# A change to a kernel

A Trainium2 kernel in Tile. Each change is traced through the code before it is run; then its result is given, and at the end why.

## The inputs

From the reference program:

~~~python
D_MODEL = 2048
BATCH = 1
SEQ = 256
DEPTH = 1
BLOCK = 128
N_BRANCH = 4
BRANCH_W = D_MODEL // 4
A_HEADS = 4
A_HD = BRANCH_W // (2 * A_HEADS)
B_WIDTH = BRANCH_W
B_BLOCKS = 8
B_CONV = 4
B_C = 8.0
C_HEADS = 4
C_HD = BRANCH_W // C_HEADS
D_HEADS = 8
D_KV = 2
D_GROUP = D_HEADS // D_KV
D_HD = BRANCH_W // D_HEADS
WINDOW = 128
D_FF = -(-8 * D_MODEL // (3 * 256)) * 256
IN_SIZES = (
    2 * A_HEADS * A_HD, 2 * A_HEADS * A_HD, 2 * A_HEADS * A_HD,
    B_WIDTH, B_WIDTH,
    C_HEADS * C_HD, C_HEADS * C_HD, C_HEADS * C_HD, C_HEADS,
    D_HEADS * D_HD, D_KV * D_HD, D_KV * D_HD,
    N_BRANCH * D_MODEL,
)
IN_COLS = sum(IN_SIZES)
RMS_EPS = 1e-6
NEG_INF = -1e30
kernel_name = 'hybrid_gated_diff_rglru_fox_swa_block'
_drawn_inputs = setup_inputs
def setup_inputs(seed: int = 0) -> dict:
    key = jax.random.key(seed)
    ks = jax.random.split(key, 26)
    f32 = jnp.float32
    def nrm(k, shape, scale):
        return jax.random.normal(k, shape, f32) * scale
    bw = B_WIDTH // B_BLOCKS
    a8 = jax.random.uniform(ks[15], (DEPTH, B_WIDTH), f32, 0.9, 0.999)
    a0 = a8 ** (1.0 / B_C)
    return {
        'x': nrm(ks[0], (BATCH, SEQ, D_MODEL), 1.0),
        'norm_mix': 1.0 + nrm(ks[1], (DEPTH, D_MODEL), 0.02),
        'w_in': nrm(ks[2], (DEPTH, D_MODEL, IN_COLS), D_MODEL ** -0.5),
        'b_gate': nrm(ks[3], (DEPTH, N_BRANCH * D_MODEL), 0.02),
        'diff_lq1': nrm(ks[4], (DEPTH, A_HD), 0.1),
        'diff_lk1': nrm(ks[5], (DEPTH, A_HD), 0.1),
        'diff_lq2': nrm(ks[6], (DEPTH, A_HD), 0.1),
        'diff_lk2': nrm(ks[7], (DEPTH, A_HD), 0.1),
        'diff_subln': 1.0 + nrm(ks[8], (DEPTH, 2 * A_HD), 0.02),
        'lru_conv_w': nrm(ks[9], (DEPTH, B_CONV, B_WIDTH), B_CONV ** -0.5),
        'lru_conv_b': nrm(ks[10], (DEPTH, B_WIDTH), 0.02),
        'lru_wa': nrm(ks[11], (DEPTH, B_BLOCKS, bw, bw), bw ** -0.5),
        'lru_ba': nrm(ks[12], (DEPTH, B_WIDTH), 0.02),
        'lru_wx': nrm(ks[13], (DEPTH, B_BLOCKS, bw, bw), bw ** -0.5),
        'lru_bx': nrm(ks[14], (DEPTH, B_WIDTH), 0.02),
        'lru_lambda': jnp.log(a0) - jnp.log1p(-a0),
        'fox_b_f': 2.0 + nrm(ks[16], (DEPTH, C_HEADS), 0.5),
        'swa_sinks': nrm(ks[17], (DEPTH, D_HEADS), 0.5),
        'w_branch': nrm(ks[18], (DEPTH, N_BRANCH, BRANCH_W, D_MODEL), BRANCH_W ** -0.5),
        'w_out': nrm(ks[19], (DEPTH, D_MODEL, D_MODEL), D_MODEL ** -0.5),
        'norm_ffn': 1.0 + nrm(ks[20], (DEPTH, D_MODEL), 0.02),
        'w_ffn_gate': nrm(ks[21], (DEPTH, D_MODEL, D_FF), D_MODEL ** -0.5),
        'w_ffn_up': nrm(ks[22], (DEPTH, D_MODEL, D_FF), D_MODEL ** -0.5),
        'w_ffn_down': nrm(ks[23], (DEPTH, D_FF, D_MODEL), D_FF ** -0.5),
        'norm_final': 1.0 + nrm(ks[24], (D_MODEL,), 0.02),
    }
def setup_inputs(seed=0):
    import zlib
    import numpy as np
    out = dict(_drawn_inputs(seed))
    spreads = {}
    factors = {'norm_mix': 2.989,
     'b_gate': 8.0,
     'diff_lk1': 4.223,
     'diff_lq2': 4.431,
     'diff_subln': 19.555,
     'lru_ba': 22.145,
     'lru_bx': 46.198,
     'swa_sinks': 44.648,
     'norm_ffn': 4.325,
     'norm_final': 22.847,
     'lru_conv_b': 4.82}
    for name, (base, spread) in spreads.items():
        noise = np.random.default_rng([zlib.crc32(name.encode()), seed]).standard_normal(out[name].shape)
        drawn = base * np.exp(spread * noise) if base else spread * noise
        out[name] = jnp.asarray(drawn.astype(out[name].dtype))
    for name, factor in factors.items():
        out[name] = (out[name] * factor).astype(out[name].dtype)
    return out
~~~

## The kernel

This version passes the check below.

~~~python
from contextlib import ExitStack
import concourse.bass as bass
import concourse.tile as tile
from concourse import mybir
from concourse.masks import make_identity
from concourse._compat import with_exitstack
F32 = mybir.dt.float32
F32R = mybir.dt.float32r
AF = mybir.ActivationFunctionType
ALU = mybir.AluOpType
AX = mybir.AxisListType
P = 128
S = 256
D = 2048
NKT = D // P
DFF = 5632
NFT = DFF // P
NEG = -1.0e30
EPS = 1.0e-6
LAM_INIT = 0.2
C_AQ, C_AK, C_AV, C_BX, C_BG, C_CQ, C_CK, C_CV, C_CF, C_GZ = (
    0, 512, 1024, 1536, 2048, 2560, 3072, 3584, 4096, 4868)
W_CF = 772
@with_exitstack
def hybrid_block_kernel(
    ctx: ExitStack,
    tc: tile.TileContext,
    x, norm_mix, w_in, b_gate, diff_lq1, diff_lk1, diff_lq2, diff_lk2, diff_subln,
    lru_conv_w, lru_conv_b, lru_wa, lru_ba, lru_wx, lru_bx, lru_lambda,
    fox_b_f, swa_sinks, w_branch, w_out, norm_ffn, w_ffn_gate, w_ffn_up, w_ffn_down,
    norm_final, out,
):
    nc = tc.nc
    x = x[0]
    out = out[0]
    w_in = w_in[0]
    w_branch = w_branch[0]
    w_out = w_out[0]
    w_fg = w_ffn_gate[0]
    w_fu = w_ffn_up[0]
    w_fd = w_ffn_down[0]
    const = ctx.enter_context(tc.tile_pool(name="const", bufs=1))
    small = ctx.enter_context(tc.tile_pool(name="small", bufs=2))
    wp = ctx.enter_context(tc.tile_pool(name="wp", bufs=4))
    uv = ctx.enter_context(tc.tile_pool(name="uv", bufs=1))
    psa = ctx.enter_context(tc.tile_pool(name="psa", bufs=2, space=bass.MemoryType.PSUM))
    psb = ctx.enter_context(tc.tile_pool(name="psb", bufs=4, space=bass.MemoryType.PSUM))
    def act(o, i, f=AF.Copy, **kw):
        return nc.scalar.activation(o, i, f, **kw)
    def tt(o, a, b, op, eng=None):
        return (eng or nc.vector).tensor_tensor(out=o, in0=a, in1=b, op=op)
    def ts(o, a, s1, s2, op0, op1=None):
        if op1 is None:
            return nc.vector.tensor_scalar(out=o, in0=a, scalar1=s1, scalar2=None, op0=op0)
        return nc.vector.tensor_scalar(out=o, in0=a, scalar1=s1, scalar2=s2, op0=op0, op1=op1)
    def stt(o, a, s, b, op0, op1, **kw):
        return nc.vector.scalar_tensor_tensor(out=o, in0=a, scalar=s, in1=b, op0=op0, op1=op1, **kw)
    def bank():
        return psb.tile([P, 512], F32, tag="ps", name="ps")
    def rd(t):
        return t.bitcast(F32)
    ident = const.tile([P, P], F32, name="ident")
    pg = const.tile([NKT, P], F32, name="pg")
    nc.scalar.dma_start(pg, norm_mix[0].rearrange("(k p) -> k p", p=P))
    make_identity(nc, ident)
    mhalf = const.tile([P, 8], F32, name="mhalf")
    nc.vector.memset(mhalf, -0.5)
    warm = const.tile([P, 8], F32, name="warm")
    act(warm, mhalf, AF.Square)
    def rsqrt(o, ms, n, scale=None):
        t = ms if scale is None else small.tile([P, n], F32, tag=f"rq_t{n}", name="rq_t")
        y = small.tile([P, n], F32, tag=f"rq_y{n}", name="rq_y")
        z = small.tile([P, n], F32, tag=f"rq_z{n}", name="rq_z")
        if scale is not None:
            ts(t, ms, scale, EPS, ALU.mult, ALU.add)
        tt(y, t, mhalf[:, :n], ALU.pow, nc.gpsimd)
        tt(z, y, y, ALU.mult)
        tt(z, z, t, ALU.mult)
        ts(z, z, -0.5, 1.5, ALU.mult, ALU.add)
        tt(o, y, z, ALU.mult)
    def log1p_series(o, e, n):
        t = small.tile([P, n], F32, tag=f"lp_t{n}", name="lp_t")
        z2 = small.tile([P, n], F32, tag=f"lp_z{n}", name="lp_z2")
        acc = small.tile([P, n], F32, tag=f"lp_a{n}", name="lp_a")
        ts(t, e, 2.0, None, ALU.add)
        nc.vector.reciprocal(t, t)
        tt(t, t, e, ALU.mult)
        tt(z2, t, t, ALU.mult)
        ts(acc, z2, 2.0 / 17.0, 2.0 / 15.0, ALU.mult, ALU.add)
        for k in (13, 11, 9, 7, 5, 3, 1):
            tt(acc, acc, z2, ALU.mult)
            ts(acc, acc, 2.0 / k, None, ALU.add)
        tt(o, acc, t, ALU.mult)
    def wpiece(src, nk, n, pin=False):
        raw = wp.tile([P, nk, n], F32, tag="raw", name="raw", bufs=5)
        nc.sync.dma_start(raw, src.rearrange("(k p) n -> p k n", p=P))
        hi = wp.tile([P, nk, n], F32R, tag="whi", name="whi")
        lo = wp.tile([P, nk, n], F32R, tag="wlo", name="wlo")
        ins = (act(hi, raw), tt(lo, raw, rd(hi), ALU.subtract))
        if pin:
            for i in ins:
                tc.keep_in_program_order(i)
        return hi, lo
    def mm3(acc, xh, xl, kt, t, wh, wl, first, last, pin=False):
        a = xh[:, kt, t * P:(t + 1) * P]
        b = xl[:, kt, t * P:(t + 1) * P]
        for x_, w_, st, sp_ in ((a, wh, first, False), (a, wl, False, False), (b, wh, False, last)):
            m = nc.tensor.matmul(acc, x_, w_, start=st, stop=sp_)
            if pin:
                tc.keep_in_program_order(m)
    later = []
    parity = [0]
    def chunk(w, xh, xl, nkt, at=4, tail=0):
        parity[0] ^= 1
        accs = [psa.tile([P, 512], F32, tag=f"acc{parity[0]}", name="acc") for _ in range(2)]
        rest = []
        for k0 in range(0, nkt, 2):
            if k0 == at:
                while later:
                    later.pop(0)()
            hi, lo = wpiece(w[k0 * P:(k0 + 2) * P, :], 2, 512)
            for j in range(2):
                kt = k0 + j
                for t in range(2):
                    if t and kt >= nkt - tail:
                        rest.append((kt, hi[:, j, :], lo[:, j, :]))
                        continue
                    mm3(accs[t], xh, xl, kt, t, hi[:, j, :], lo[:, j, :], kt == 0, kt == nkt - 1,
                        pin=kt >= nkt - tail)
        for kt, h, lo in rest:
            mm3(accs[1], xh, xl, kt, 1, h, lo, kt == 0, kt == nkt - 1, pin=True)
        return accs
    def trans_bank(nat, c0, nblk):
        pt = bank()
        for i in range(nblk):
            for t in range(2):
                nc.tensor.transpose(pt[:, i * S + t * P:i * S + (t + 1) * P],
                                    nat[:, t, (c0 + i) * P:(c0 + i + 1) * P], ident)
        return pt
    def to_T(nat, th, tl, kt0, nblk=4, c0=0, gcol=None, pin=False):
        for i in range(0, nblk, 2):
            pt = trans_bank(nat, c0 + i, 2)
            if gcol is None:
                h = th[:, kt0 + i:kt0 + i + 2, :].rearrange("p a b -> p (a b)")
                lo = tl[:, kt0 + i:kt0 + i + 2, :].rearrange("p a b -> p (a b)")
                act(h, pt)
                tt(lo, pt, rd(h), ALU.subtract)
            else:
                for j in range(2):
                    g = gcol(i + j)
                    ins = (act(th[:, kt0 + i + j, :], pt[:, j * S:(j + 1) * S], scale=g),
                           stt(tl[:, kt0 + i + j, :], pt[:, j * S:(j + 1) * S], g,
                               rd(th[:, kt0 + i + j, :]), ALU.mult, ALU.subtract))
                    if pin:
                        for m in ins:
                            tc.keep_in_program_order(m)
    y12 = ExitStack()
    yp = y12.enter_context(tc.tile_pool(name="yp", bufs=1))
    gx = ExitStack()
    gp = gx.enter_context(tc.tile_pool(name="gp", bufs=2, side="right"))
    att = ExitStack()
    ap_ = att.enter_context(tc.tile_pool(name="attn", bufs=1, side="right"))
    uth = uv.tile([P, NKT, S], F32R, tag="th", name="uth")
    utl = uv.tile([P, NKT, S], F32R, tag="tl", name="utl")
    zb = const.tile([P, 512], mybir.dt.bfloat16, name="zb")
    nc.vector.memset(zb, 0.0)
    warm_ps = bank()
    def pe_warm(n):
        for _ in range(n):
            tc.keep_in_program_order(nc.tensor.matmul(warm_ps, zb[:, :P], zb, start=True, stop=True))
    pe_warm(6)
    ptg = bank()
    nc.tensor.transpose(ptg[:, :NKT], pg, ident[:NKT, :NKT])
    gmix = const.tile([P, NKT], F32, name="gmix")
    nc.vector.tensor_copy(gmix, ptg[:, :NKT])
    ss = small.tile([P, 2, 4], F32, name="ss")
    xq_tiles = []
    accd = [psa.tile([P, 512], F32, tag=f"acc{1 - i // 2}", name="acc") for i in range(4)]
    n1 = W_CF - 512
    def x_load(kt):
        if kt % 4 == 0:
            xq_tiles.append(gp.tile([P, 2, 512], F32, tag="gate" if kt % 8 else "mixed", name="xq"))
        c0 = kt % 4 * P
        nc.sync.dma_start(xq_tiles[-1][:, :, c0:c0 + S],
                          x[:, kt * P:(kt + 2) * P].rearrange("(t p) n -> p t n", p=P))
    def x_trans(kt):
        pt = trans_bank(xq_tiles[kt // 4], kt % 4, 1)[:, :S]
        g = gmix[:, kt:kt + 1]
        tc.keep_in_program_order(act(uth[:, kt, :], pt, scale=g))
        tc.keep_in_program_order(stt(utl[:, kt, :], pt, g, rd(uth[:, kt, :]), ALU.mult, ALU.subtract))
    x_load(0)
    x_trans(0)
    pe_warm(3)
    for kt in range(NKT):
        hi, lo = wpiece(w_in[kt * P:(kt + 1) * P, C_CF:C_CF + W_CF], 1, W_CF, pin=True)
        if kt == 1:
            x_load(2)
        elif kt % 2 == 0 and 2 <= kt < NKT - 2:
            x_load(kt + 2)
        if kt < NKT - 1:
            x_trans(kt + 1)
        for t in range(2):
            mm3(accd[t][:, :n1], uth, utl, kt, t, hi[:, 0, :n1], lo[:, 0, :n1], kt == 0, kt == NKT - 1)
        for t in range(2):
            mm3(accd[2 + t], uth, utl, kt, t, hi[:, 0, n1:], lo[:, 0, n1:], kt == 0, kt == NKT - 1)
        if kt % 4 in (1, 2):
            junk = ap_.tile([P, 512], F32, tag="junk", name="junk")
            q, t = kt // 4, kt % 4 - 1
            tc.keep_in_program_order(act(junk, xq_tiles[q][:, t, :], AF.Square, accum_out=ss[:, t, q:q + 1]))
    pr = ap_.tile([P, P], F32, name="pr")
    nc.gpsimd.memset(pr, 0.0)
    nc.gpsimd.dma_start(pr[0:16, :], norm_ffn[0].rearrange("(k p) -> k p", p=P))
    nc.gpsimd.dma_start(pr[16:32, :], lru_conv_w[0].rearrange("k (j p) -> (k j) p", p=P))
    nc.gpsimd.dma_start(pr[32:36, :], lru_conv_b[0].rearrange("(j p) -> j p", p=P))
    nc.gpsimd.dma_start(pr[36:40, :], lru_ba[0].rearrange("(j p) -> j p", p=P))
    nc.gpsimd.dma_start(pr[40:44, :], lru_bx[0].rearrange("(j p) -> j p", p=P))
    nc.gpsimd.dma_start(pr[44:48, :], lru_lambda[0].rearrange("(j p) -> j p", p=P))
    nc.gpsimd.dma_start(pr[48:49, :], diff_subln)
    ptp = bank()
    nc.tensor.transpose(ptp[:, :P], pr, ident)
    prm = const.tile([P, 64], F32, name="prm")
    nc.vector.tensor_copy(prm, ptp[:, :64])
    gffn = prm[:, 0:16]
    gsub = small.tile([P, 1], F32, name="gsub", bufs=1)
    ts(gsub, prm[:, 48:49], 1.0 - LAM_INIT, None, ALU.mult)
    wab = ap_.tile([P, 4, P], F32, name="wab")
    wxb = ap_.tile([P, 4, P], F32, name="wxb")
    for wt, src in ((wab, lru_wa), (wxb, lru_wx)):
        nc.gpsimd.memset(wt, 0.0)
        v = src[0].rearrange("(j two) c d -> two c j d", two=2)
        nc.gpsimd.dma_start(wt[0:64, :, 0:64], v[0])
        nc.gpsimd.dma_start(wt[64:128, :, 64:128], v[1])
    sinks = ap_.tile([P, 8], F32, name="sinks")
    nc.gpsimd.dma_start(sinks, swa_sinks[0].partition_broadcast(P))
    foxb = ap_.tile([P, 4], F32, name="foxb")
    nc.gpsimd.dma_start(foxb, fox_b_f[0].partition_broadcast(P))
    dl = ap_.tile([P, 4, 64], F32, name="dl")
    for i, v in enumerate((diff_lq1, diff_lq2, diff_lk1, diff_lk2)):
        nc.gpsimd.dma_start(dl[:, i, :], v[0].partition_broadcast(P))
    nba = ap_.tile([P, S], F32, name="nba")
    nc.gpsimd.iota(nba, pattern=[[1, S]], base=-P, channel_multiplier=-1,
                   allow_small_or_imprecise_dtypes=True)
    nc.gpsimd.affine_select(out=nba, in_=nba, pattern=[[-1, S]], compare_op=ALU.is_ge,
                            fill=NEG, base=P, channel_multiplier=1)
    nbd = ap_.tile([P, S], F32, name="nbd")
    nc.gpsimd.affine_select(out=nbd, in_=nba, pattern=[[1, S]], compare_op=ALU.is_ge,
                            fill=NEG, base=-1, channel_multiplier=-1)
    cmask = ap_.tile([P, S], F32, name="cmask")
    nc.gpsimd.memset(cmask, 0.0)
    nc.gpsimd.affine_select(out=cmask, in_=cmask, pattern=[[-1, S]], compare_op=ALU.is_ge,
                            fill=NEG, base=P, channel_multiplier=1)
    tri = ap_.tile([P, S], F32, name="tri")
    nc.gpsimd.memset(tri, 1.0)
    nc.gpsimd.affine_select(out=tri, in_=tri, pattern=[[1, S]], compare_op=ALU.is_ge,
                            fill=0.0, base=0, channel_multiplier=-1)
    hmask = ap_.tile([P, 2], F32, name="hmask")
    nc.gpsimd.memset(hmask, 1.0)
    nc.gpsimd.affine_select(out=hmask[:, 0:1], in_=hmask[:, 0:1], pattern=[[0, 1]], compare_op=ALU.is_ge,
                            fill=0.0, base=63, channel_multiplier=-1)
    nc.gpsimd.affine_select(out=hmask[:, 1:2], in_=hmask[:, 1:2], pattern=[[0, 1]], compare_op=ALU.is_ge,
                            fill=0.0, base=-64, channel_multiplier=1)
    ms = small.tile([P, 2], F32, name="ms", bufs=1)
    nc.vector.tensor_reduce(out=ms, in_=ss, axis=AX.X, op=ALU.add)
    rstd = const.tile([P, 2], F32, name="rstd")
    rsqrt(rstd, ms, 2, 1.0 / D)
    rstd8 = const.tile([P, 2], F32, name="rstd8")
    ts(rstd8, rstd, 0.125, None, ALU.mult)
    rstdc = const.tile([P, 2], F32, name="rstdc")
    ts(rstdc, rstd, float(P) ** -0.5, None, ALU.mult)
    def evac_nat(accs, r, tag="nat"):
        t4 = ap_.tile([P, 2, 512], F32, tag=tag, name="nat4", bufs=3 if tag == "nat" else None)
        act(t4[:, 0, :], accs[0], scale=r[:, 0:1])
        ts(t4[:, 1, :], accs[1], r[:, 1:2], None, ALU.mult)
        return t4
    def t4tile(name):
        return ap_.tile([P, 4, S], F32, tag="t4", name=name, bufs=6)
    def qT_of(nat, name):
        qT = t4tile(name)
        for i in (0, 2):
            pt = trans_bank(nat, i, 2)
            act(qT[:, i:i + 2, :].rearrange("p a b -> p (a b)"), pt)
        return qT
    def y_out(yn, n, gcol=None):
        yh = yp.tile([P, 4, S], F32R, tag=f"yh{n}", name="yh")
        yl = yp.tile([P, 4, S], F32R, tag=f"yl{n}", name="yl")
        to_T(yn, yh, yl, 0, gcol=gcol)
        return yh, yl
    def softmax_T(pw, nkt):
        pt = bank()
        for i in range(2):
            for kt in range(nkt):
                nc.tensor.transpose(pt[:, (i * nkt + kt) * P:(i * nkt + kt + 1) * P],
                                    pw[:, i, kt * P:(kt + 1) * P], ident)
        wT = ap_.tile([P, 2, 2 * P], F32, tag="wT", name="wT", bufs=2)
        act(wT[:, :, :nkt * P], pt[:, :2 * nkt * P].rearrange("p (a b) -> p a b", a=2))
        return wT
    cfx = ap_.tile([P, 2, 4], F32, name="cfx")
    dqn = ap_.tile([P, 2, 512], F32, tag="nat", name="dqn", bufs=3)
    dkd = ap_.tile([P, 2, 2, 2, 64], F32, name="dkd")
    dvn = ap_.tile([P, 2, P], F32, name="dvn")
    for t in range(2):
        act(dqn[:, t, 0:256], accd[t][:, 4:260], scale=rstd8[:, t:t + 1])
        stt(cfx[:, t, :], accd[t][:, 0:4], rstd[:, t:t + 1], foxb, ALU.mult, ALU.add)
        ts(dqn[:, t, 256:512], accd[2 + t][:, 0:256], rstd8[:, t:t + 1], None, ALU.mult)
        kk = accd[2 + t][:, 256:384].rearrange("p (g d) -> p g d", g=2)
        for d2 in range(2):
            act(dkd[:, t, :, d2, :], kk, scale=rstd[:, t:t + 1])
        ts(dvn[:, t, :], accd[2 + t][:, 384:512], rstd[:, t:t + 1], None, ALU.mult)
    def branch_D():
        qT = qT_of(dqn, "dqT")
        kp = t4tile("dkp").rearrange("p (g h) s -> p g h s", g=2)
        for g in range(2):
            pt = bank()
            for t in range(2):
                nc.tensor.transpose(pt[:, t * P:(t + 1) * P],
                                    dkd[:, t, g].rearrange("p a b -> p (a b)"), ident)
            act(kp[:, g, 0, :], pt[:, :S], scale=hmask[:, 0:1])
            ts(kp[:, g, 1, :], pt[:, :S], hmask[:, 1:2], None, ALU.mult)
        nsink = ap_.tile([P, 8], F32, name="nsink")
        tc.keep_in_program_order(ts(nsink, sinks, -1.0, None, ALU.mult))
        yn = ap_.tile([P, 2, 512], F32, tag="nat", name="ynD", bufs=3)
        for qb in range(2):
            nk = (qb + 1) * P
            nkt = qb + 1
            bias = nbd if qb else nbd[:, P:S]
            py = bank()
            den = small.tile([P, 8], F32, tag="den", name="den")
            for j in range(4):
                g = j // 2
                pl = bank()
                nc.tensor.matmul(pl[:, :2 * nk], qT[:, j, qb * P:(qb + 1) * P], kp[:, g, :, 0:nk],
                                 start=True, stop=True)
                L = ap_.tile([P, 2, S], F32, tag="L", name="L", bufs=4)[:, :, :nk]
                for hf in range(2):
                    stt(L[:, hf, :], bias, 2.0 ** -(2 * j + hf + 1), pl[:, hf * nk:(hf + 1) * nk],
                        ALU.mult, ALU.add)
                nm = small.tile([P, 2], F32, tag="nm", name="nm")
                nc.vector.tensor_reduce(out=nm, in_=L, axis=AX.X, op=ALU.max, negate=True)
                tt(nm, nm, nsink[:, 2 * j:2 * j + 2], ALU.min)
                sd = small.tile([P, 2], F32, tag="sd", name="sd")
                tt(sd, sinks[:, 2 * j:2 * j + 2], nm, ALU.add)
                act(sd, sd, AF.Exp)
                sm = small.tile([P, 2], F32, tag="sm", name="sm")
                for hf in range(2):
                    act(L[:, hf, :], L[:, hf, :], AF.Exp, bias=nm[:, hf:hf + 1], accum_out=sm[:, hf:hf + 1])
                tt(den[:, 2 * j:2 * j + 2], sm, sd, ALU.add)
                wT = softmax_T(L, nkt)
                for hf in range(2):
                    for kt in range(nkt):
                        nc.tensor.matmul(py[:, (2 * j + hf) * 64:(2 * j + hf + 1) * 64],
                                         wT[:, hf, kt * P:(kt + 1) * P], dvn[:, kt, g * 64:(g + 1) * 64],
                                         start=(kt == 0), stop=(kt == nkt - 1))
            nc.vector.reciprocal(den, den)
            tt(yn[:, qb, :].rearrange("p (h d) -> p h d", h=8), py.rearrange("p (h d) -> p h d", h=8),
               den.unsqueeze(2).to_broadcast([P, 8, 64]), ALU.mult)
        return y_out(yn, 3)
    yD = branch_D()
    acc_bx = chunk(w_in[:, C_BX:C_BX + 512], uth, utl, NKT)
    bxn = evac_nat(acc_bx, rstd)
    def to_ch(nat, dst):
        for i in (0, 2):
            pt = trans_bank(nat, i, 2)
            act(dst[:, i:i + 2], pt.rearrange("p (a b) -> p a b", a=2))
    xbp = ap_.tile([P, 4, S + 3], F32, name="xbp")
    nc.gpsimd.memset(xbp[:, :, 0:3], 0.0)
    to_ch(bxn, xbp[:, :, 3:S + 3])
    xc = t4tile("xc")
    for j in range(4):
        ts(xc[:, j, :], xbp[:, j, 0:S], prm[:, 16 + j:17 + j], prm[:, 32 + j:33 + j], ALU.mult, ALU.add)
        for k in range(1, 4):
            stt(xc[:, j, :], xbp[:, j, k:k + S], prm[:, 16 + 4 * k + j:17 + 4 * k + j], xc[:, j, :],
                ALU.mult, ALU.add)
    sp = small.tile([P, 4], F32, name="sp", bufs=1)
    nl = small.tile([P, 4], F32, name="nl", bufs=1)
    lamc = prm[:, 44:48]
    ts(nl, lamc, -1.0, None, ALU.mult)
    tt(sp, nl, lamc, ALU.min)
    act(sp, sp, AF.Exp)
    log1p_series(sp, sp, 4)
    stt(sp, nl, 0.0, sp, ALU.max, ALU.add)
    nsp8 = small.tile([P, 4], F32, name="nsp8", bufs=1)
    ts(nsp8, sp, -8.0, None, ALU.mult)
    ts(sp, sp, 8.0, None, ALU.mult)
    rr = t4tile("rr")
    ii = t4tile("ii")
    for dst, wt, b0 in ((rr, wab, 36), (ii, wxb, 40)):
        for j0 in (0, 2):
            pt = bank()
            for j in (j0, j0 + 1):
                nc.tensor.matmul(pt[:, (j - j0) * S:(j - j0 + 1) * S], wt[:, j, :], xc[:, j, :],
                                 start=True, stop=True)
            for j in (j0, j0 + 1):
                act(dst[:, j, :], pt[:, (j - j0) * S:(j - j0 + 1) * S], AF.Sigmoid,
                    bias=prm[:, b0 + j:b0 + j + 1])
    aa = t4tile("aa")
    for j in range(4):
        act(aa[:, j, :], rr[:, j, :], AF.Exp, scale=nsp8[:, j:j + 1])
        act(rr[:, j, :], rr[:, j, :], AF.Tanh, scale=sp[:, j:j + 1])
    f4 = lambda t: t.rearrange("p a b -> p (a b)")
    tt(f4(ii), f4(ii), f4(xc), ALU.mult, nc.gpsimd)
    q4 = t4tile("q4")
    tt(f4(q4), f4(aa), f4(aa), ALU.mult, nc.gpsimd)
    stt(f4(q4), f4(q4), 1.0, f4(rr), ALU.add, ALU.mult)
    act(f4(q4), f4(q4), AF.Sqrt)
    tt(f4(q4), f4(q4), f4(ii), ALU.mult, nc.gpsimd)
    hh = t4tile("hh")
    for j in range(4):
        nc.vector.tensor_tensor_scan(hh[:, j, :], aa[:, j, :], q4[:, j, :], 0.0, ALU.mult, ALU.add)
    acc_bg = chunk(w_in[:, C_BG:C_BG + 512], uth, utl, NKT)
    bgn = evac_nat(acc_bg, rstd)
    gb = t4tile("gb")
    to_ch(bgn, gb)
    act(f4(gb), f4(gb), AF.Gelu_apprx_tanh)
    tt(f4(gb), f4(gb), f4(hh), ALU.mult, nc.gpsimd)
    yBh = yp.tile([P, 4, S], F32R, tag="yh1", name="yh")
    yBl = yp.tile([P, 4, S], F32R, tag="yl1", name="yl")
    act(f4(yBh), f4(gb))
    tt(f4(yBl), f4(gb), rd(f4(yBh)), ALU.subtract)
    nlf = small.tile([P, 8], F32, name="nlf", bufs=1)
    cx = cfx.rearrange("p a b -> p (a b)")
    cneg = small.tile([P, 8], F32, name="cneg", bufs=1)
    ts(cneg, cx, -1.0, None, ALU.mult)
    tt(nlf, cneg, cx, ALU.min)
    act(nlf, nlf, AF.Exp)
    log1p_series(nlf, nlf, 8)
    stt(nlf, cneg, 0.0, nlf, ALU.max, ALU.add)
    nlb = t4tile("nlb").rearrange("p a (b c) -> p (a b) c", c=P)
    nc.gpsimd.tensor_copy(nlb, nlf.unsqueeze(2).to_broadcast([P, 8, P]))
    pcq = bank()
    nc.tensor.matmul(pcq[:, 0:4], tri[:, 0:P], nlf[:, 0:4], start=True, stop=True)
    nc.tensor.matmul(pcq[:, 4:8], tri[:, P:S], nlf[:, 0:4], start=True, stop=False)
    nc.tensor.matmul(pcq[:, 4:8], tri[:, 0:P], nlf[:, 4:8], start=False, stop=True)
    ncq = small.tile([P, 8], F32, name="ncq", bufs=1)
    nc.vector.tensor_copy(ncq, pcq[:, 0:8])
    acc = chunk(w_in[:, C_CQ:C_CQ + 512], uth, utl, NKT)
    cqT = qT_of(evac_nat(acc, rstdc), "cqT")
    acc = chunk(w_in[:, C_CK:C_CK + 512], uth, utl, NKT)
    ckT = qT_of(evac_nat(acc, rstd), "ckT")
    acc = chunk(w_in[:, C_CV:C_CV + 512], uth, utl, NKT)
    cvn = evac_nat(acc, rstd)
    def branch_C():
        yn = ap_.tile([P, 2, 512], F32, tag="nat", name="ynC", bufs=3)
        for qb in range(2):
            nk = (qb + 1) * P
            nkt = qb + 1
            bias = cmask if qb else cmask[:, P:S]
            py = bank()
            sm = small.tile([P, 4], F32, tag="smc", name="smc")
            for j in range(2):
                L = ap_.tile([P, 2, S], F32, tag="L", name="L", bufs=4)[:, :, :nk]
                pl = bank()
                for hf in range(2):
                    h = 2 * j + hf
                    o = pl[:, hf * S:hf * S + nk]
                    nc.tensor.matmul(o, cqT[:, h, qb * P:(qb + 1) * P], ckT[:, h, 0:nk],
                                     start=True, stop=False)
                    nc.tensor.matmul(o, nlb[:, h, :], tri[:, 0:nk], start=False, stop=(qb == 0))
                    if qb:
                        nc.tensor.matmul(pl[:, hf * S + P:(hf + 1) * S], nlb[:, 4 + h, :], tri[:, 0:P],
                                         start=False, stop=True)
                    stt(L[:, hf, :], o, ncq[:, 4 * qb + h:4 * qb + h + 1], bias, ALU.subtract, ALU.add)
                nm = small.tile([P, 2], F32, tag="nm", name="nm")
                nc.vector.tensor_reduce(out=nm, in_=L, axis=AX.X, op=ALU.max, negate=True)
                for hf in range(2):
                    act(L[:, hf, :], L[:, hf, :], AF.Exp, bias=nm[:, hf:hf + 1],
                        accum_out=sm[:, 2 * j + hf:2 * j + hf + 1])
                wT = softmax_T(L, nkt)
                for hf in range(2):
                    h = 2 * j + hf
                    for kt in range(nkt):
                        nc.tensor.matmul(py[:, h * P:(h + 1) * P], wT[:, hf, kt * P:(kt + 1) * P],
                                         cvn[:, kt, h * P:(h + 1) * P], start=(kt == 0), stop=(kt == nkt - 1))
            nc.vector.reciprocal(sm, sm)
            tt(yn[:, qb, :].rearrange("p (h d) -> p h d", h=4), py.rearrange("p (h d) -> p h d", h=4),
               sm.unsqueeze(2).to_broadcast([P, 4, P]), ALU.mult)
        return y_out(yn, 2)
    yC = branch_C()
    lamt = small.tile([P, 4], F32, name="lamt", bufs=1)
    tt(dl[:, 0:2, :], dl[:, 0:2, :], dl[:, 2:4, :], ALU.mult)
    nc.vector.tensor_reduce(out=lamt[:, 0:2], in_=dl[:, 0:2, :], axis=AX.X, op=ALU.add)
    act(lamt[:, 0:2], lamt[:, 0:2], AF.Exp)
    tt(lamt[:, 2:3], lamt[:, 1:2], lamt[:, 0:1], ALU.subtract)
    ts(lamt[:, 2:3], lamt[:, 2:3], LAM_INIT, None, ALU.subtract)
    acc = chunk(w_in[:, C_AQ:C_AQ + 512], uth, utl, NKT)
    aqT = qT_of(evac_nat(acc, rstd8), "aqT")
    acc = chunk(w_in[:, C_AK:C_AK + 512], uth, utl, NKT)
    akn = evac_nat(acc, rstd)
    akp = [t4tile("akp").rearrange("p (a b) c -> p a b c", a=2) for _ in range(2)]
    for i in (0, 2):
        pt = trans_bank(akn, i, 2)
        pv = pt.rearrange("p (a b) -> p a b", a=2)
        act(akp[i // 2][:, :, 0, :], pv, scale=hmask[:, 0:1])
        ts(akp[i // 2][:, :, 1, :], pv, hmask[:, 1:2], None, ALU.mult)
    acc = chunk(w_in[:, C_AV:C_AV + 512], uth, utl, NKT)
    avn = evac_nat(acc, rstd)
    def branch_A():
        yn = ap_.tile([P, 2, 512], F32, tag="nat", name="ynA", bufs=3)
        for qb in range(2):
            nk = (qb + 1) * P
            nkt = qb + 1
            bias = nba if qb else nba[:, P:S]
            py = bank()
            sm = small.tile([P, 4, 2], F32, tag="sma", name="sma")
            rc = small.tile([P, 4], F32, tag="rca", name="rca")
            for j in range(2):
                W = ap_.tile([P, 2, S], F32, tag="L", name="W", bufs=4)[:, :, :nk]
                for hf in range(2):
                    h = 2 * j + hf
                    pl = bank()
                    nc.tensor.matmul(pl[:, :2 * nk], aqT[:, h, qb * P:(qb + 1) * P], akp[j][:, hf, :, 0:nk],
                                     start=True, stop=True)
                    L = ap_.tile([P, 2, S], F32, tag="L", name="L", bufs=4)[:, :, :nk]
                    stt(L, bias.unsqueeze(1).to_broadcast([P, 2, nk]), 2.0 ** -(2 * (h + 1)),
                        pl[:, :2 * nk].rearrange("p (a b) -> p a b", a=2), ALU.mult, ALU.add)
                    nm = small.tile([P, 2], F32, tag="nm", name="nm")
                    nc.vector.tensor_reduce(out=nm, in_=L, axis=AX.X, op=ALU.max, negate=True)
                    for m in range(2):
                        act(L[:, m, :], L[:, m, :], AF.Exp, bias=nm[:, m:m + 1], accum_out=sm[:, h, m:m + 1])
                    nc.vector.reciprocal(rc[:, h:h + 1], sm[:, h, 1:2])
                    stt(rc[:, h:h + 1], sm[:, h, 0:1], lamt[:, 2:3], rc[:, h:h + 1], ALU.mult, ALU.mult)
                    stt(W[:, hf, :], L[:, 1, :], rc[:, h:h + 1], L[:, 0, :], ALU.mult, ALU.add)
                wT = softmax_T(W, nkt)
                for hf in range(2):
                    h = 2 * j + hf
                    for kt in range(nkt):
                        nc.tensor.matmul(py[:, h * P:(h + 1) * P], wT[:, hf, kt * P:(kt + 1) * P],
                                         avn[:, kt, h * P:(h + 1) * P], start=(kt == 0), stop=(kt == nkt - 1))
            r0 = small.tile([P, 4], F32, tag="r0a", name="r0a")
            nc.vector.reciprocal(r0, sm[:, :, 0])
            y4 = yn[:, qb, :].rearrange("p (h d) -> p h d", h=4)
            tt(y4, py.rearrange("p (h d) -> p h d", h=4), r0.unsqueeze(2).to_broadcast([P, 4, P]), ALU.mult)
            sq = ap_.tile([P, 512], F32, tag="junk", name="sqa")
            tt(sq, yn[:, qb, :], yn[:, qb, :], ALU.mult, nc.gpsimd)
            m4 = small.tile([P, 4], F32, tag="m4", name="m4")
            nc.vector.tensor_reduce(out=m4, in_=sq.rearrange("p (h d) -> p h d", h=4), axis=AX.X, op=ALU.add)
            rsqrt(r0, m4, 4, 1.0 / P)
            tt(y4, y4, r0.unsqueeze(2).to_broadcast([P, 4, P]), ALU.mult)
        return y_out(yn, 0, gcol=lambda i: gsub)
    yA = branch_A()
    att.close()
    mx = ExitStack()
    mxp = mx.enter_context(tc.tile_pool(name="mxp", bufs=1, side="right"))
    mth = mxp.tile([P, NKT, S], F32R, name="mth")
    mtl = mxp.tile([P, NKT, S], F32R, name="mtl")
    ys = {0: yA, 1: (yBh, yBl), 2: yC, 3: yD}
    units = [(0, 1), (0, 3), (0, 2), (1, 1), (1, 3), (0, 0), (1, 2), (1, 0)]
    units += [(c, n) for c in (2, 3) for n in (1, 3, 2, 0)]
    mixed_of = {}
    for c, n in units:
        if n == 1:
            mixed_of[c] = gp.tile([P, 2, 512], F32, tag="mixed", name="mixed")
        mixed = mixed_of[c]
        col = n * D + c * 512
        bb = gp.tile([P, 512], F32, tag="bb", name="bb")
        nc.gpsimd.dma_start(bb, b_gate[0, col:col + 512].partition_broadcast(P))
        ag = chunk(w_in[:, C_GZ + col:C_GZ + col + 512], uth, utl, NKT)
        gate = gp.tile([P, 2, 512], F32, tag="gate", name="gate")
        for t in range(2):
            stt(gate[:, t, :], ag[t], rstd[:, t:t + 1], bb, ALU.mult, ALU.add)
        act(gate, gate, AF.Sigmoid)
        pp = chunk(w_branch[n, :, c * 512:(c + 1) * 512], ys[n][0], ys[n][1], 4)
        for t in range(2):
            if n == 1:
                tt(mixed[:, t, :], gate[:, t, :], pp[t], ALU.mult)
            else:
                tt(gate[:, t, :], gate[:, t, :], pp[t], ALU.mult)
                tt(mixed[:, t, :], mixed[:, t, :], gate[:, t, :], ALU.add, nc.gpsimd)
        if n == 0:
            later.append(lambda m=mixed, c=c: to_T(m, mth, mtl, 4 * c))
    y12.close()
    hp = ctx.enter_context(tc.tile_pool(name="hp", bufs=1))
    hn = hp.tile([P, 2, D], F32, name="hn")
    fp = ctx.enter_context(tc.tile_pool(name="fp", bufs=2))
    vth = uv.tile([P, NKT, S], F32R, tag="th", name="vth")
    vtl = uv.tile([P, NKT, S], F32R, tag="tl", name="vtl")
    ss2 = small.tile([P, 2, 4], F32, name="ss2", bufs=1)
    def sumsq(dst, src):
        junk = fp.tile([P, 512], F32, tag="junk", name="junk2", bufs=1)
        act(junk, src, AF.Square, accum_out=dst)
    for c in range(4):
        cs = slice(c * 512, (c + 1) * 512)
        nc.sync.dma_start(hn[:, :, cs], x[:, cs].rearrange("(t p) n -> p t n", p=P))
        acc = chunk(w_out[:, cs], mth, mtl, NKT)
        for t in range(2):
            tt(hn[:, t, cs], hn[:, t, cs], acc[t], ALU.add)
        later.append(lambda c=c, cs=cs: to_T(hn[:, :, cs], vth, vtl, 4 * c,
                                             gcol=lambda i: gffn[:, 4 * c + i:4 * c + i + 1]))
        for t in range(2):
            sumsq(ss2[:, t, c:c + 1], hn[:, t, cs])
    mx.close()
    gx.close()
    rstd2 = const.tile([P, 2], F32, name="rstd2")
    ms2 = small.tile([P, 2], F32, name="ms2", bufs=1)
    nc.vector.tensor_reduce(out=ms2, in_=ss2, axis=AX.X, op=ALU.add)
    rsqrt(rstd2, ms2, 2, 1.0 / D)
    hid = ctx.enter_context(tc.tile_pool(name="hid", bufs=1))
    hth = hid.tile([P, NFT, S], F32R, name="hth")
    htl = hid.tile([P, NFT, S], F32R, name="htl")
    for f in range(DFF // 512):
        fs = slice(f * 512, (f + 1) * 512)
        ag = chunk(w_fg[:, fs], vth, vtl, NKT)
        hd = fp.tile([P, 2, 512], F32, tag="hd", name="hd")
        for t in range(2):
            act(hd[:, t, :], ag[t], AF.Silu, scale=rstd2[:, t:t + 1])
        au = chunk(w_fu[:, fs], vth, vtl, NKT)
        for t in range(2):
            stt(hd[:, t, :], au[t], rstd2[:, t:t + 1], hd[:, t, :], ALU.mult, ALU.mult)
        later.append(lambda hd=hd, f=f: to_T(hd, hth, htl, 4 * f))
    gfin = uv.tile([P, D], F32, tag="th", name="gfin")
    nc.gpsimd.dma_start(gfin, norm_final.partition_broadcast(P))
    ss3 = small.tile([P, 2, 4], F32, name="ss3", bufs=1)
    pre3 = small.tile([P, 2], F32, name="pre3", bufs=1)
    for c in range(4):
        cs = slice(c * 512, (c + 1) * 512)
        acc = chunk(w_fd[:, cs], hth, htl, NFT, tail=8 if c == 3 else 0)
        for t in range(2):
            tt(hn[:, t, cs], hn[:, t, cs], acc[t], ALU.add)
            sumsq(ss3[:, t, c:c + 1], hn[:, t, cs])
            if c < 3:
                tt(hn[:, t, cs], hn[:, t, cs], gfin[:, cs], ALU.mult, nc.gpsimd)
                continue
            ms3, r, z, r3 = (small.tile([P, 1], F32, tag=f"r3{i}", name="r3") for i in range(4))
            stt(ms3, ss3[:, t, 3:4], 1.0 / D, pre3[:, t:t + 1], ALU.mult, ALU.add)
            tt(r, ms3, mhalf[:, 0:1], ALU.pow, nc.gpsimd)
            tc.keep_in_program_order(tt(hn[:, t, cs], hn[:, t, cs], gfin[:, cs], ALU.mult))
            stt(z, ms3, r, r, ALU.mult, ALU.mult)
            ts(z, z, -0.5, 1.5, ALU.mult, ALU.add)
            tt(r3, r, z, ALU.mult)
            for i in range(4):
                o = hn[:, t, i * 512:(i + 1) * 512]
                if i % 2:
                    act(o, o, scale=r3)
                else:
                    ts(o, o, r, z, ALU.mult, ALU.mult)
                nc.sync.dma_start(out[t * P:(t + 1) * P, i * 512:(i + 1) * 512], o)
        if c == 2:
            nc.vector.tensor_reduce(out=pre3, in_=ss3[:, :, 0:3], axis=AX.X, op=ALU.add)
            ts(pre3, pre3, 1.0 / D, EPS, ALU.mult, ALU.add)
_INS = ['x', 'norm_mix', 'w_in', 'b_gate', 'diff_lq1', 'diff_lk1', 'diff_lq2', 'diff_lk2', 'diff_subln',
        'lru_conv_w', 'lru_conv_b', 'lru_wa', 'lru_ba', 'lru_wx', 'lru_bx', 'lru_lambda',
        'fox_b_f', 'swa_sinks', 'w_branch', 'w_out', 'norm_ffn', 'w_ffn_gate', 'w_ffn_up', 'w_ffn_down',
        'norm_final']
_OUTS = [((1, 256, 2048), 'float32')]
def kernel(**inputs):
    import numpy as _np
    import concourse.bacc as _bacc
    import concourse.tile as _tile
    from concourse import mybir as _mybir
    from concourse.bass_utils import run_bass_kernel_spmd as _run
    nc = _bacc.Bacc("TRN2", target_bir_lowering=False, num_devices=1)
    arrays, args = {}, []
    for name in _INS:
        a = _np.ascontiguousarray(inputs[name])
        arrays[f"in_{name}_dram"] = a
        args.append(nc.dram_tensor(f"in_{name}_dram", a.shape, _mybir.dt.from_np(a.dtype), kind="ExternalInput").ap())
    for i, (shape, dtype) in enumerate(_OUTS):
        dt = _mybir.dt.from_np(_np.dtype(dtype))
        args.append(nc.dram_tensor(f"out_{i}_dram", shape, dt, kind="ExternalOutput").ap())
    with _tile.TileContext(nc, schedule_with_timeline_sim=True) as tc:
        hybrid_block_kernel(tc, *args)
    r = _run(nc, [arrays], core_ids=[0])
    got = tuple(r.results[0][f"out_{i}_dram"] for i in range(len(_OUTS)))
    return got[0]
~~~

## The check

Each version is built for the chip and then run in the instruction-level simulator with its race detector on. The run must end, and the outputs must be finite and agree with the reference within bounds. A version can fail by a data race, a semaphore race, a deadlock, NaN or inf, wrong values, a read of memory that it has not written, or a refusal by the build. The simulator fills memory that was never written with NaN and refuses most reads of bytes that still belong to an earlier tile. Tile gives a tile its slot at its first write; tiles of one tag take their slots in the order in which the code first writes them, while other ready work may be reordered; a deadlock over slots is found when the kernel is built.

## Change 1, to the kernel above

~~~diff
--- before.py
+++ after.py
@@ -137,9 +137,9 @@
                 nc.tensor.transpose(pt[:, i * S + t * P:i * S + (t + 1) * P],
                                     nat[:, t, (c0 + i) * P:(c0 + i + 1) * P], ident)
         return pt
-    def to_T(nat, th, tl, kt0, nblk=4, c0=0, gcol=None, pin=False):
-        for i in range(0, nblk, 2):
-            pt = trans_bank(nat, c0 + i, 2)
+    def to_T(nat, th, tl, kt0, gcol=None):
+        for i in (0, 2):
+            pt = trans_bank(nat, i, 2)
             if gcol is None:
                 h = th[:, kt0 + i:kt0 + i + 2, :].rearrange("p a b -> p (a b)")
                 lo = tl[:, kt0 + i:kt0 + i + 2, :].rearrange("p a b -> p (a b)")
@@ -148,12 +148,9 @@
             else:
                 for j in range(2):
                     g = gcol(i + j)
-                    ins = (act(th[:, kt0 + i + j, :], pt[:, j * S:(j + 1) * S], scale=g),
-                           stt(tl[:, kt0 + i + j, :], pt[:, j * S:(j + 1) * S], g,
-                               rd(th[:, kt0 + i + j, :]), ALU.mult, ALU.subtract))
-                    if pin:
-                        for m in ins:
-                            tc.keep_in_program_order(m)
+                    act(th[:, kt0 + i + j, :], pt[:, j * S:(j + 1) * S], scale=g)
+                    stt(tl[:, kt0 + i + j, :], pt[:, j * S:(j + 1) * S], g,
+                        rd(th[:, kt0 + i + j, :]), ALU.mult, ALU.subtract)
     y12 = ExitStack()
     yp = y12.enter_context(tc.tile_pool(name="yp", bufs=1))
     gx = ExitStack()
@@ -267,8 +264,8 @@
     ts(rstd8, rstd, 0.125, None, ALU.mult)
     rstdc = const.tile([P, 2], F32, name="rstdc")
     ts(rstdc, rstd, float(P) ** -0.5, None, ALU.mult)
-    def evac_nat(accs, r, tag="nat"):
-        t4 = ap_.tile([P, 2, 512], F32, tag=tag, name="nat4", bufs=3 if tag == "nat" else None)
+    def evac_nat(accs, r):
+        t4 = ap_.tile([P, 2, 512], F32, tag="nat", name="nat4", bufs=3)
         act(t4[:, 0, :], accs[0], scale=r[:, 0:1])
         ts(t4[:, 1, :], accs[1], r[:, 1:2], None, ALU.mult)
         return t4
@@ -612,7 +609,7 @@
     pre3 = small.tile([P, 2], F32, name="pre3", bufs=1)
     for c in range(4):
         cs = slice(c * 512, (c + 1) * 512)
-        acc = chunk(w_fd[:, cs], hth, htl, NFT, tail=8 if c == 3 else 0)
+        acc = chunk(w_fd[:, cs], hth, htl, NFT, tail=6 if c == 3 else 0)
         for t in range(2):
             tt(hn[:, t, cs], hn[:, t, cs], acc[t], ALU.add)
             sumsq(ss3[:, t, c:c + 1], hn[:, t, cs])
~~~

### Trace

1. Hunks in order.
 - Hunk 1: `to_T` loses `nblk`, `c0` and `pin`. The loop becomes `for i in (0, 2)` and the call becomes `trans_bank(nat, i, 2)`. It touches PSUM tag `ps` and the destinations `th`/`tl`.
 - Hunk 2: the gcol branch of `to_T` issues the same `act` and `stt` without collecting them in `ins` and without the `if pin` block.
 - Hunk 3: `evac_nat` loses `tag` and allocates tag "nat" with `bufs=3`.
 - Hunk 4: the last `w_fd` chunk gets `tail=6` in place of 8. It touches the held `whi`/`wlo` slots (wp, bufs 4), the pinned matmuls and the two accumulator banks.

2. Does any caller of `to_T` still pass a removed argument?
 - `to_T(yn, yh, yl, 0, gcol=gcol)` in `y_out`: four positional arguments plus gcol.
 - `to_T(m, mth, mtl, 4 * c)`: four positional.
 - `to_T(hn[:, :, cs], vth, vtl, 4 * c, gcol=lambda i: ...)`: four plus gcol.
 - `to_T(hd, hth, htl, 4 * f)`: four positional.
 None passes nblk, c0 or pin, so the signature accepts all of them.

3. Are the same blocks transposed? The old `range(0, nblk, 2)` with nblk=4 gives 0 and 2, and the old `c0 + i` with c0=0 gives i. The new tuple gives 0 and 2. At i=0, blocks 0 and 1 fill columns 0 to 511 of one bank. At i=2, blocks 2 and 3 fill the next bank. The destinations are `kt0 + i` and `kt0 + i + 1`, so kt0 to kt0+3 are all written. For f=10, kt0=40, and rows 40 to 43 of `hth` are filled, which matches NFT=44.

4. Did the removed `if pin` block hold any order in place? The default was False and step 2 shows that no caller set it, so no instruction ever received that pin. The `stt` reads `rd(th[...])`, which the preceding `act` writes. That is a read after write on a tile, and Tile orders it with a semaphore. Operands are as before: one PSUM input `pt`, an SBUF column `g`, and an SBUF second tensor. The Trainium skill limits a VectorE instruction to one PSUM tensor input, and this one has one.

5. Does any call to `evac_nat` name a tag? The calls are `evac_nat(acc_bx, rstd)`, `evac_nat(acc_bg, rstd)`, and those with `(acc, rstdc)`, `(acc, rstd)` and `(acc, rstd8)`. All have two arguments. The old expression gave bufs=3 for "nat", so slot count and tile size are the same. The other users of that tag, `dqn`, `ynD`, `ynC` and `ynA`, also say `bufs=3`. The nat rotation is unaltered.

6. Hunk 4, loop by hand with nkt=44 and tail=6, where the threshold is 44-6=38.
 - First trip, k0=0: kt 0 and 1, both t run at once. At kt=0, start=True for both banks, and pin is False.
 - Trip k0=4: `later` is emptied, but at c=3 it is already empty, since the last append (f=10) was popped during c=0. That pop put rows 40 to 43 of `hth` in program order ahead of their readers at kt=40.
 - Trip k0=36: kt 36 and 37, below 38, so both t still run directly.
 - Trip k0=38: kt=38 is at the threshold. t=0 runs pinned and t=1 goes to `rest`.
 - Last trip, k0=42: kt 42 and 43. t=0 at kt=43 carries `last` and closes accs[0].
 - `rest` then holds kt 38, 39, 40, 41, 42, 43, each with its own hi and lo views. The final loop runs them on accs[1], and kt=43 stops the group.

7. Is any kt missed or doubled for accs[1]? Direct trips cover 0 to 37, which is 38 values. Deferred ones cover 38 to 43, which is 6. The total is 44. With kt=0 direct, start happens once. The deferred matmuls get `kt == 0` False, so they add. Because 38 is even, a piece is never split between direct and deferred use.

8. Can the held pieces run out of slots? `whi` and `wlo` each have 4 slots. The pieces held by `rest` are k0=38, 40 and 42, three of four. Piece 42 is piece number 21 of the chunk. Its slot was likely last used by piece 17 (k0=34), whose readers at kt 34 and 35 are all direct and earlier. Pieces 19, 20 and 21 sit in three of the four slots. The other slot likely holds piece 18 (k0=36), also wholly direct. No later `wpiece` exists after this chunk, so nothing waits for slots that the held pieces keep. `raw` tiles are freed after the `act` and the subtraction that split them.

9. Could the pins make a cycle? Pinned are the t=0 matmuls from kt=38 (18 instructions) and then the 18 of `rest`. The unpinned matmuls of accs[1] up to kt=37 need only pieces up to k0=36. The first pinned `rest` matmul must follow those through its dependency on the same accumulator tile, and they depend on nothing pinned later in this chunk. The pinned t=0 matmuls need pieces 38, 40 and 42, whose slots are released by readers at kt up to 35. Those readers include unpinned t=1 matmuls, which do not depend on pinned ones. The pinned `tt` on `gfin` comes later in program order and depends on the add from the accumulators. All edges point forward.

10. PSUM during the split. accs[0] and accs[1] are two tiles of one tag with bufs 2, so they sit in separate banks. After kt=43 of t=0, VectorE reads accs[0] for `tt(hn[:, 0, cs], ...)` while TensorE still writes accs[1]. The Trainium skill makes a collision a matter of bank and quadrant, and the banks differ here. For t=1, the add reads accs[1], which the last `rest` matmul writes, and Tile's dependency orders that read.

11. Numerics: each accumulator still adds kt in ascending order with the same three products per kt. Values are unaltered apart from timing. Output stores, `pre3`, `r` and `z` are unchanged. No space is added by any hunk.

12. Weighing: hunks 1 to 3 remove arguments that no call used. Hunk 4 moves a threshold to another even value and reduces the held pieces from four to three of four slots. The riskiest access is the deferred read of piece k0=38 by `rest`, closed by `wp` having bufs=4 and by k0=42 being the last piece written. The forecast is a pass, with a small remainder for scheduling effects that the printed lines do not show.

Verdict before the run: it passes the check (chance of passing: 96 in 100).

### Result

The version passed the check.

## Why change 1 passed

A near version deadlocked:

~~~text
DeadlockException: Deadlock detected!
Tile whi_11435 (needed by I-11437, InstActivation from kernel.py::49) is waiting for a slot of tag 'whi' (without tag= or offset=, a tile's tag is its name) of pool 'wp' (bufs=4); all of that tag's slots are held by whi_11387, whi_11399, whi_11411, whi_11423.
If the tiles on a line above must be live at the same time, raise bufs= for their tag or give some of them another tag.
  line 659, in kernel: with _tile.TileContext(nc, schedule_with_timeline_sim=True) as tc:
~~~

From that version to this one:

~~~diff
--- before.py
+++ after.py
@@ -138,7 +138,7 @@
                                     nat[:, t, (c0 + i) * P:(c0 + i + 1) * P], ident)
         return pt
-    def to_T(nat, th, tl, kt0, nblk=4, c0=0, gcol=None, pin=False):
-        for i in range(0, nblk, 2):
-            pt = trans_bank(nat, c0 + i, 2)
+    def to_T(nat, th, tl, kt0, gcol=None):
+        for i in (0, 2):
+            pt = trans_bank(nat, i, 2)
             if gcol is None:
                 h = th[:, kt0 + i:kt0 + i + 2, :].rearrange("p a b -> p (a b)")
@@ -149,10 +149,7 @@
                 for j in range(2):
                     g = gcol(i + j)
-                    ins = (act(th[:, kt0 + i + j, :], pt[:, j * S:(j + 1) * S], scale=g),
-                           stt(tl[:, kt0 + i + j, :], pt[:, j * S:(j + 1) * S], g,
-                               rd(th[:, kt0 + i + j, :]), ALU.mult, ALU.subtract))
-                    if pin:
-                        for m in ins:
-                            tc.keep_in_program_order(m)
+                    act(th[:, kt0 + i + j, :], pt[:, j * S:(j + 1) * S], scale=g)
+                    stt(tl[:, kt0 + i + j, :], pt[:, j * S:(j + 1) * S], g,
+                        rd(th[:, kt0 + i + j, :]), ALU.mult, ALU.subtract)
     y12 = ExitStack()
     yp = y12.enter_context(tc.tile_pool(name="yp", bufs=1))
@@ -268,6 +265,6 @@
     rstdc = const.tile([P, 2], F32, name="rstdc")
     ts(rstdc, rstd, float(P) ** -0.5, None, ALU.mult)
-    def evac_nat(accs, r, tag="nat"):
-        t4 = ap_.tile([P, 2, 512], F32, tag=tag, name="nat4", bufs=3 if tag == "nat" else None)
+    def evac_nat(accs, r):
+        t4 = ap_.tile([P, 2, 512], F32, tag="nat", name="nat4", bufs=3)
         act(t4[:, 0, :], accs[0], scale=r[:, 0:1])
         ts(t4[:, 1, :], accs[1], r[:, 1:2], None, ALU.mult)
@@ -613,5 +610,5 @@
     for c in range(4):
         cs = slice(c * 512, (c + 1) * 512)
-        acc = chunk(w_fd[:, cs], hth, htl, NFT, tail=10 if c == 3 else 0)
+        acc = chunk(w_fd[:, cs], hth, htl, NFT, tail=6 if c == 3 else 0)
         for t in range(2):
             tt(hn[:, t, cs], hn[:, t, cs], acc[t], ALU.add)
~~~

The risk lies in the last `w_fd` chunk, where `rest` keeps the t=1 matmuls of the tail until every t=0 matmul has been emitted. Each piece of two kt stays live in its `whi`/`wlo` slot until then, and `wp` has `bufs=4`. With `tail=6` the threshold is 44 - 6 = 38, so the pieces with k0 = 38, 40 and 42 are held: three of four slots. The last piece likely takes the slot of k0=34, whose readers all run directly. No `wpiece` follows.

The near version's differing line says `tail=10`: threshold 34, held pieces 34, 36, 38, 40 and 42, five for four slots. Its message fits: `whi_11435` waits while `whi_11387`, `whi_11399`, `whi_11411` and `whi_11423` hold every slot, likely k0=42 against 34, 36, 38 and 40. The t=1 readers that would free a slot are pinned after the t=0 matmuls, and the last of those need k0=42. Whether the schedule would get through without those pins is not run.

The deciding rule comes from the code and the message: pieces held past the pinned t=0 matmuls must not exceed `bufs`. The other differing lines drop arguments that no caller passes, so they change nothing.

On a chip. No chip run of this version is shown, and a pass in the simulator leaves that open.

The trace in hindsight. Step 8 decided it: it counts three held pieces in four slots and finds that no piece is written after k0=42. Step 9 adds that the pins point only forward, the other half of the argument. Recounted: 22 pieces, three slots for k0 = 38, 40 and 42, 18 pinned t=0 matmuls and 18 in `rest`, and 38 direct plus 6 deferred making 44. Step 12's four held pieces under `tail=8` (36, 38, 40, 42) is also right. The pass settles the slot and pin doubts for the build; `tail=8` passing shows that four held pieces fit as well.

To carry over. When a tail length changes in a loop that defers pinned readers of rotating tiles, count the pieces held across the whole tail and compare that with the tag's `bufs`, including the piece still to be written.
